# A change to a kernel

A Trainium2 kernel in raw Bass. Each change is traced through the code before it is run; then its result is given, and at the end why.

## The inputs

From the reference program:

~~~python
D_MODEL = 2048
BATCH = 1
SEQ = 256
DEPTH = 1
DEC_BATCH = 8
DEC_SEQ = 1
PAST_LEN = 256
PAGE_SIZE = 128
N_META = 16
SB_HEADS = 16
SB_HEAD_DIM = 64
D_ATTN = SB_HEADS * SB_HEAD_DIM
SB_SCALE = SB_HEAD_DIM ** -0.5
SB_BIAS_INIT = -7.0
Q_BLOCK = 128
D_CONV = D_MODEL // 2
CONV_WIDTH = 31
PEER_HEADS = 8
PEER_N_KEYS = 128
PEER_N_EXPERTS = PEER_N_KEYS * PEER_N_KEYS
PEER_QUERY_DIM = 256
PEER_HALF = PEER_QUERY_DIM // 2
PEER_TOPK = 16
PEER_TOKEN_CHUNK = 128
IN_COLS = 3 * D_ATTN + 2 * D_CONV + 2 * D_MODEL
SPLITS = (D_ATTN, 2 * D_ATTN, 3 * D_ATTN, 3 * D_ATTN + 2 * D_CONV, 3 * D_ATTN + 2 * D_CONV + D_MODEL)
RMS_EPS = 1e-6
LN_EPS = 1e-5
kernel_name = "hybrid_stickbreak_conformer_peer_step"
_drawn_inputs = setup_inputs
def setup_inputs(seed: int = 0) -> dict:
    key = jax.random.key(seed)
    ks = jax.random.split(key, 24)
    n_pages = PAST_LEN // PAGE_SIZE
    n_used = DEC_BATCH * n_pages
    n_pool = n_used + (n_used + 3) // 4
    f32 = jnp.float32
    def nrm(k, shape, scale):
        return jax.random.normal(k, shape, f32) * scale
    page_table = jax.random.permutation(ks[0], n_pool)[:n_used].reshape(DEC_BATCH, n_pages).astype(jnp.int32)
    return {
        'x_prompt': nrm(ks[1], (BATCH, SEQ, D_MODEL), 1.0),
        'x_sample': nrm(ks[2], (DEC_BATCH, DEC_SEQ, D_MODEL), 1.0),
        'cache_k': nrm(ks[3], (DEPTH, n_pool, PAGE_SIZE, SB_HEADS, SB_HEAD_DIM), 1.0),
        'cache_v': nrm(ks[4], (DEPTH, n_pool, PAGE_SIZE, SB_HEADS, SB_HEAD_DIM), 1.0),
        'state_conv': nrm(ks[5], (DEPTH, DEC_BATCH, CONV_WIDTH - 1, D_CONV), 0.5),
        'page_table': page_table,
        'meta_tokens': nrm(ks[6], (N_META, D_MODEL), 1.0),
        'norm_mix_g': 1.0 + nrm(ks[7], (DEPTH, D_MODEL), 0.02),
        'w_in': nrm(ks[8], (DEPTH, D_MODEL, IN_COLS), D_MODEL ** -0.5),
        'sb_bias': SB_BIAS_INIT + nrm(ks[22], (DEPTH, SB_HEADS), 0.1),
        'w_dw': nrm(ks[9], (DEPTH, CONV_WIDTH, D_CONV), CONV_WIDTH ** -0.5),
        'b_dw': nrm(ks[10], (DEPTH, D_CONV), 0.02),
        'conv_ln_g': 1.0 + nrm(ks[11], (DEPTH, D_CONV), 0.02),
        'conv_ln_b': nrm(ks[12], (DEPTH, D_CONV), 0.02),
        'w_branch_attn': nrm(ks[13], (DEPTH, D_ATTN, D_MODEL), D_ATTN ** -0.5),
        'w_branch_conv': nrm(ks[14], (DEPTH, D_CONV, D_MODEL), D_CONV ** -0.5),
        'w_out': nrm(ks[15], (DEPTH, D_MODEL, D_MODEL), D_MODEL ** -0.5),
        'norm_ffn_g': 1.0 + nrm(ks[16], (DEPTH, D_MODEL), 0.02),
        'w_query': nrm(ks[17], (DEPTH, D_MODEL, PEER_HEADS * PEER_QUERY_DIM), D_MODEL ** -0.5),
        'sub_keys': nrm(ks[18], (DEPTH, 2, PEER_N_KEYS, PEER_HALF), PEER_HALF ** -0.5),
        'expert_u': nrm(ks[19], (DEPTH, PEER_N_EXPERTS, D_MODEL), D_MODEL ** -0.5),
        'expert_v': nrm(ks[20], (DEPTH, PEER_N_EXPERTS, D_MODEL), 0.5 * PEER_HEADS ** -0.5),
        'norm_final_g': 1.0 + nrm(ks[21], (D_MODEL,), 0.02),
    }
def setup_inputs(seed=0):
    import zlib
    import numpy as np
    out = dict(_drawn_inputs(seed))
    spreads = {}
    factors = {'cache_k': 3.058,
     'cache_v': 2.873,
     'sb_bias': 8.0,
     'b_dw': 3.749,
     'conv_ln_g': 4.952,
     'conv_ln_b': 5.439,
     'w_branch_attn': 2.854,
     'norm_ffn_g': 4.301,
     'norm_final_g': 2.759}
    for name, (base, spread) in spreads.items():
        noise = np.random.default_rng([zlib.crc32(name.encode()), seed]).standard_normal(out[name].shape)
        drawn = base * np.exp(spread * noise) if base else spread * noise
        out[name] = __import__('jax').numpy.asarray(drawn.astype(out[name].dtype))
    for name, factor in factors.items():
        out[name] = (out[name] * factor).astype(out[name].dtype)
    return out
~~~

## The kernel

This version passes the check below. Parts that the changes do not touch are left out, as marked.

~~~python
from contextlib import ExitStack
import concourse.bass as bass
from concourse import mybir
F32 = mybir.dt.float32
F32R = mybir.dt.float32r
U32 = mybir.dt.uint32
I32 = mybir.dt.int32
ACT = mybir.ActivationFunctionType
ALU = mybir.AluOpType
AX_X = mybir.AxisListType.X
P = 128
D = 2048
KD = D // P
SEQ, DEC, META = 256, 8, 16
LIVE = SEQ + DEC
NT = LIVE + META
HEADS, HD = 16, 64
DA = HEADS * HD
KA = DA // P
# ... lines 20 to 22 left out
PAGES = 2
# ... lines 24 to 54 left out
def program(nc, ctx, weights, xT, gains, u_tiles, expert_v, v_rows, cache_k, cache_v, stateT, page_table, sb_bias,
          w_dwT, conv_vecs, sub_keysT, yT, kvT, conv_p, conv_s):
    at = {}
    base = 16512
    def place(name, offset, shape, dt=F32):
        size = 4
        for n in shape[1:]:
            size *= n
        t = nc.alloc_sbuf_tensor_at(name, shape, dt, offset=base + offset)
        at[name] = -(-(offset + size) // 32) * 32
        return t
# ... lines 66 to 68 left out
    ident = place("ident", at["lo3"], [P, P])
    ones = place("ones", at["ident"], [P, P])
    iota = place("iota", at["ones"], [P, P])
    gain = place("gain", at["iota"], [P, 3, KD])
    bias = place("bias", at["gain"], [P, HEADS])
    eps = place("eps", at["bias"], [P, 2])
    pages = place("pages", at["eps"], [P, DEC * PAGES], I32)
    page_f = place("page_f", at["pages"], [P, DEC * PAGES])
    part = place("part", at["page_f"], [P, 2])
    rows = place("rows", at["part"], [P, DEC * PAGES], I32)
    neg_tri = place("neg_tri", at["rows"], [P, P])
# ... lines 80 to 85 left out
    total = place("total", at["rows"], [P, LIVE])
    widx = place("widx", at["rows"], [P, RT, PH, PK], I32)
    ust = [place(f"ust{b}", at["total"] + 4 * TG * b, [P, TG]) for b in range(2)]
    wsum = place("wsum", at["ust1"], [P, RT, 1, PK])
    sums = place("sums", at["wsum"], [P, 2, TT, PH])
# ... lines 91 to 93 left out
    same = place("same", at["gu"], [P, TG])
    poff = place("poff", at["same"], [P, 3])
    assert at["poff"] <= early
    X = 38400
    assert early <= X
# ... lines 99 to 103 left out
    attn = place("attn", at["yc"], [P, KA, LIVE])
    qkv = place("qkv", at["attn"], [P, 3 * KA, NT])
    work = place("work", at["qkv"], [P, 4, NT])
# ... lines 107 to 112 left out
    cv = place("cv", at["h_lo"], [P, KC, PADC + META + SEQ])
# ... lines 114 to 118 left out
    qb = [place("qb0", X, [P, DA]), place("qb1", X + 11 * 1056, [P, DA])]
    prod = place("prod", at["qb0"], [P, DA])
    q8 = place("q8", at["qb0"], [DEC, DA])
    zd = place("zd", X + 8 * 1056, [P, DEC, PAGES, HEADS])
    ed = place("ed", at["zd"], [P, DEC, PAGES, HEADS])
    sd = place("sd", at["ed"], [P, DEC, PAGES, HEADS])
    assert at["sd"] <= X + 11 * 1056 and at["qb1"] <= X + 16 * 1056
    ring = place("ring", X + 16 * 1056, [P, 4, DA])
    assert at["ring"] <= Y
    GH = 4
    ZW, ZM = GH * 384, 256
    z = place("z", Y, [P, ZW + ZM])
    e = place("e", at["z"], [P, ZW + ZM])
    vn = place("vn", at["e"], [P, 2, 2, P])
    vb = place("vb", at["vn"], [GH * META, 2, P])
    assert at["vb"] <= at["x"]
    sp_hi = place("sp_hi", at["stn"], [P, ZW + ZM], F32R)
    kvbd = place("kvbd", at["sp_hi"], [P, 2 * KA, GH * META])
    selb = place("selb", at["kvbd"], [P, 7 * META])
    tri16 = place("tri16", at["selb"], [GH * META, GH * META])
# ... lines 139 to 147 stand in the diff
    tri16_r = place("tri16_r", at["selb_r"], [GH * META, GH * META], F32R)
    zeros = place("zeros", at["tri16_r"], [P, TD])
    assert at["zeros"] <= 212800
# ... lines 151 to 158 stand in the diff
    mx = [place("mx_hi", QK + 33792, [P, KD, LIVE], F32R), place("mx_lo", QK + 50688, [P, KD, LIVE], F32R)]
    t2 = place("t2", at["mx_lo"], [P, 2, LIVE])
    W2 = Y + 110592
    work2 = place("work2", W2, [P, 4, LIVE])
# ... lines 163 to 172 left out
    assert at["gat2"] <= at["scratch"]
# ... lines 174 to 194 left out
    assert Y + 4 * offs[0] <= W2
    gsel = carve(4 * PH * PK).rearrange("p (q t k) -> p q t k", q=2, t=2)
    SPARE_PAIR = spare // TD // 2
    assert offs[0] <= NK * LIVE
# ... lines 199 to 202 left out
    assert at["gidx"] <= 212800
    x2 = place("x2", X, [P, KD, LIVE])
    whl = [place(f"whl{s}", (at["scratch"], at["W"])[s], [P, 2, 2, TD], F32R) for s in range(2)]
    assert at["whl0"] <= at["chosen"] and 3 * (at["whl1"] - at["W"]) <= at["wld"] - at["W"]
# ... lines 207 to 209 left out
    assert at["half_sum"] <= at["fin_r"]
    gat = [place(f"gat{b}", at["fin_r"] + 4096 * b, [P, HALF * P]) for b in range(2)]
    assert at["gat1"] <= Y
    gat.append(gat2)
    ps = ctx.enter_context(nc.psum_tensor("ps", [P, 8, 512], F32))
# ... lines 215 to 219 left out
    q_dram = nc.dram_tensor("q_spill", [DEC, DA], F32, kind="Internal").ap()
# ... lines 221 to 265 left out
    def pe_tile(pe, i, b, rhs, n, bank=None):
# ... lines 267 to 312 left out
    def norm_scaled(src, slots, s, j, g, rs, n):
        nc.vector.scalar_tensor_tensor(out=slots[:, s, 0:n], in0=src[:, j, 0:n],
                                       scalar=gain[:, g, j:j + 1] if isinstance(j, int) else gain[:, g, bass.ds(j, 1)],
# ... lines 316 to 336 left out
    page_in = [sem(f"page_in{s}") for s in range(4)]
    page_used, zd_done, q_tr, q8_done = sem("page_used"), sem("zd_done"), sem("q_tr"), sem("q8_done")
    q_out_dram, pick_done, epad_zero = sem("q_out_dram"), sem("pick_done"), sem("epad_zero")
    qb_in = [sem("qb_in0"), sem("qb_in1")]
    vm_ready, dec_out = sem("vm_ready"), sem("dec_out")
# ... lines 342 to 348 left out
    t_added, a_ready, o_ready, o_done = sem("t_added"), sem("a_ready"), sem("o_ready"), sem("o_done")
    act_go, pe_go, dve_go = sem("act_go"), sem("pe_go"), sem("dve_go")
    NG = HEADS // GH
    NP = DEC * PAGES
# ... lines 353 to 359 left out
    PAIR_SOFT = PAIR_K + DEC
    PAIR_PAGES = PAIR_SOFT + 2
# ... lines 362 to 369 left out
        both = [fresh.pop(0)]
# ... lines 371 to 385 left out
    assert sum(TAPS_IN) >= TAPS_LEFT and len(STATE_AT) == KC
    ZCOLS = [slice(0, (ZW + ZM) // 2), slice((ZW + ZM) // 2, ZW + ZM)]
# ... lines 388 to 400 left out
    with nc.Block() as block:
        @block.sync
        def _(sp):
# ... lines 404 to 423 left out
            sp.dma_start(kvT.rearrange("(j p) t -> p j t", p=P), qkv[:, KA:3 * KA, :]).then_inc(kv_done, 16)
            stream(PAIR_V + 2, PAIR_GLU + 2)
            sp.wait_ge(conv_done, 3 * KC)
            sp.dma_start(conv_p.rearrange("(j p) t -> p j t", p=P), cv[:, :, META + SEQ:]).then_inc(kv_done, 16)
# ... lines 428 to 433 left out
        def _(pool):
# ... lines 435 to 440 left out
            nc.gpsimd.memset(ident[:], 0.0).then_inc(const_ready, 1)
# ... lines 442 to 448 left out
            nc.gpsimd.affine_select(out=ident[:], in_=ident[:], compare_op=ALU.not_equal, fill=1.0, base=0,
# ... lines 450 to 457 left out
                           allow_small_or_imprecise_dtypes=True).then_inc(const_ready, 1)
            nc.gpsimd.iota(part[:], pattern=[[0, 2]], base=0, channel_multiplier=1,
                           allow_small_or_imprecise_dtypes=True).then_inc(part_ready, 1)
            pool.wait_ge(rows_ready, 1)
# ... lines 462 to 471 stand in the diff
                page(n)
            pool.wait_ge(const_ready, 10 + KC)
            nc.gpsimd.memset(kvbd[:], 0.0).then_inc(bd_made, 1)
            nc.gpsimd.memset(selb[:], 0.0).then_inc(bd_made, 1)
            nc.gpsimd.memset(m16[:], 1.0).then_inc(bd_made, 1)
            nc.gpsimd.memset(z[:, ZW:ZW + ZM], 0.0).then_inc(bd_ready, 1)
            nc.gpsimd.memset(epad[:], 0.0).then_inc(epad_zero, 1)
            nc.gpsimd.affine_select(out=tri16[:].rearrange("p (a b) -> p a b", a=GH),
                                    in_=neg_tri[0:GH * META, 0:GH * META].rearrange("p (a b) -> p a b", a=GH),
                                    compare_op=ALU.is_ge, fill=0.0, base=META - 1, pattern=[[META, GH], [0, META]],
                                    channel_multiplier=-1).then_inc(bd_ready, 1)
            pool.wait_ge(bd_made, 3)
            nc.gpsimd.memset(selb[:, 3 * META:4 * META], -1.0).then_inc(bd_ready, 1)
            nc.gpsimd.affine_select(out=m16[:], in_=m16[:], compare_op=ALU.is_ge, fill=0.0, base=0,
                                    pattern=[[-META, GH]], channel_multiplier=1).then_inc(bd_made, 1)
            pool.wait_ge(bd_made, 4)
            nc.gpsimd.affine_select(out=m16[:], in_=m16[:], compare_op=ALU.is_ge, fill=0.0, base=META - 1,
                                    pattern=[[META, GH]], channel_multiplier=-1).then_inc(bd_ready, 1)
# ... lines 490 to 494 left out
            for n in range(4, NP + 4):
                pool.wait_ge(page_used, n - 3)
                page(n)
                if n % 2 and n < NP:
# ... lines 499 to 501 left out
            for n in range(4):
                pool.wait_ge(page_in[n], 16 * 5)
            for r in range(2):
                for odd in range(2):
                    c = 2 * META * odd + META * r
                    pool.wait_ge(bd_ready, 4 + 2 * r + odd)
                    nc.gpsimd.tensor_copy(
                        kvbd[HD * r:HD * r + HD].rearrange("p (j o) c -> p j o c", o=2)[:, :, odd, c:c + META],
                        qkv[HD * r:HD * r + HD, KA:3 * KA].rearrange("p (j o) t -> p j o t", o=2)[:, :, odd, LIVE:NT])\
                        .then_inc(bd_ready, 1)
            pool.wait_ge(bd_ready, 8)
            for n in range(NP + 4, 2 * NP):
                pool.wait_ge(page_used, n // 4 * 4)
# ... lines 515 to 519 left out
        def _(act):
# ... lines 521 to 533 left out
            def copy_out(b):
                def f(i):
                    nc.scalar.copy(qkv[:, 2 * i + b, :], ps[:, b, 0:NT]).then_inc(tile_free[b], 1)
# ... lines 537 to 557 left out
            def keep_z(g):
                act.wait_ge(z_ready, 2 * (g + 1))
                for i in (0, 2, 1, 3):
                    nc.scalar.activation(main_of(z, i), main_bank(i), ACT.Identity,
                                         bias=bias[:, GH * g + i:GH * g + i + 1]).then_inc(z_kept, 1)
                act.wait_ge(last_ready, 2 * (g + 1))
                for i in (0, 2, 1, 3):
                    nc.scalar.activation(last_of(z, i), last_bank(i), ACT.Identity,
                                         bias=bias[:, GH * g + i:GH * g + i + 1]).then_inc(z_kept, 1)
# ... lines 567 to 592 left out
            for i in range(PAIR_V, PAIR_GLU):
                for r in range(4):
                    split_hi(act, 8 * i, AHEAD + r)
                    if i == PAIR_SOFT and r == 3:
                        act.wait_ge(d_vec, 1)
                        nc.scalar.activation(ed[:], zd[:], ACT.Abs).then_inc(d_act, 1)
                tile_done(act, i, 0)
                glu_gate(i)
                for r in range(4):
# ... lines 602 to 606 left out
                        act.wait_ge(d_act, 2)
                        nc.scalar.activation(ed[:], ed[:], ACT.Ln, bias=1.0).then_inc(d_act, 1)
                    if i == PAIR_PAGES and r == 0:
                        act.wait_ge(epad_zero, 1)
# ... lines 611 to 619 stand in the diff
                hi_one(t, 0)
                keep_z(g)
                hi_one(t, 1)
                abs_z(g)
# ... lines 624 to 639 left out
                nc.scalar.copy(sp_hi[:], e[:]).then_inc(sp_parts, 1)
# ... lines 641 to 654 left out
                if g == NG - 1:
# ... lines 656 to 658 left out
                    act.wait_ge(o_done, 3)
                    act.wait_ge(d_vec, 3)
                    nc.scalar.copy(at_p[0][:, 0:KA // 2], attn[:, 0:KA // 2]).then_inc(at_hi, 1)
# ... lines 662 to 664 left out
                if g == NG - 1:
                    act.wait_ge(o_done, NG + 1)
                    nc.scalar.copy(at_p[0][:, KA // 2:KA], attn[:, KA // 2:KA]).then_inc(at_hi, 1)
                out(t + 7)
        @block.tensor
        def _(pe):
            pe.sem_inc(o_done, 1)
# ... lines 672 to 691 left out
            for j in range(KA):
                m = pe.transpose(ps[0:DEC, 2 + j // 4, P * (j % 4):P * (j % 4) + P], qkv[:, j, SEQ:LIVE], ident[:])
# ... lines 694 to 699 left out
            def head(g, i):
                r, j = HD * (i % 2), 2 * g + i // 2
                return qkv[r:r + HD, j], qkv[r:r + HD, KA + j]
            def values(g):
                pe.wait_ge(o_done, g + 1)
                for blk in range(2):
                    for j in range(2):
                        m = pe.transpose(ps[:, 5, P * (2 * blk + j):P * (2 * blk + j) + P], qkv[:, 2 * KA + 2 * g + j, P * blk:P * blk + P],
                                         ident[:])
                m.then_inc(vt_ready, 1)
                for j in range(2):
                    pe.transpose(ps[0:GH * META, 7, ZM + P * j:ZM + P * j + P], kvbd[:, KA + 2 * g + j, :],
                                 ident[:])
            def scores(g):
                for i in range(GH):
                    q, k = head(g, i)
                    m = pe.matmul(main_bank(i), k[:, 0:P], q[:, 0:SEQ], start=True, stop=True)
# ... lines 717 to 720 left out
                for i in range(GH):
                    q, k = head(g, i)
                    m = pe.matmul(last_bank(i), k[:, P:SEQ], q[:, P:SEQ], start=True, stop=True)
# ... lines 724 to 731 stand in the diff
                pe.wait_ge(sp_parts, 3 * (g + 1))
                for b in range(2):
                    o = ps[:, 2 + b, :]
# ... lines 735 to 741 left out
                for n in range(2):
                    m = pe.matmul(ps[:, 4, :], neg_tri_r[:], parts[n][:, 1024:ZW], start=n == 0, stop=n == 1)
                m.then_inc(t_ready, 1)
                o = ps[0:GH * META, 7, 0:ZM]
                for n in range(2):
                    pe.matmul(o, tri16_r[:], parts[n][0:GH * META, ZW:], start=n == 0, stop=False)
                for i in range(GH):
                    mine = selb_r[:, META * (3 - i):META * (7 - i)]
                    for n in range(2):
                        pe.matmul(o, mine, main_of(parts[n], i), start=False, stop=False)
                    for n in range(2):
                        m = pe.matmul(o[:, P:256], mine, last_of(parts[n], i), start=False,
                                      stop=i == GH - 1 and n == 1)
                m.then_inc(tm_ready, 1)
            def outputs(g):
# ... lines 757 to 767 stand in the diff
                                      start=False, stop=True, skip_group_check=True)
                m.then_inc(o_ready, 1)
            def suffix_decode():
                pe.wait_ge(d_vec, 2)
                pe.matmul(ps[:, 6, 0:256], neg_tri[:], sd[:], start=True, stop=False)
                pe.matmul(ps[:, 6, 0:256].rearrange("p (b g h) -> p b g h", b=DEC, g=PAGES)[:, :, 0, :], neg_ones[:],
                          sd[:, :, 1, :], start=False, stop=True).then_inc(d_pe, 1)
            def page_outputs(q):
                for s in range(4):
# ... lines 777 to 791 stand in the diff
                    pe.wait_ge(tile_free[b], i + 1)
                    pe_tile(pe, i, b, h, NT)
                if i == PAIR_PAGES - 1:
                    suffix_decode()
                if i == PAIR_PAGES:
# ... lines 797 to 805 stand in the diff
            for t in range(GATE_TILES):
                gate_tile(t)
                if t in T_AFTER:
                    suffix_sums(T_AFTER.index(t))
# ... lines 810 to 817 left out
        def _(dve):
# ... lines 819 to 830 left out
            def q_out(t):
                tile_done(dve, t // 2, t % 2)
                bank = t if t < 4 else t % 2
                nc.vector.scalar_tensor_tensor(out=qkv[:, t, 0:LIVE], in0=ps[:, bank, 0:LIVE], scalar=HD ** -0.5,
# ... lines 835 to 876 left out
            nc.vector.tensor_scalar(rows[:], page_f[:], float(P), part[:, 0:1], ALU.mult,
                                    ALU.add).then_inc(rows_ready, 1)
            four(split_lo, dve, PAIR_Q, 0)
            dve.wait_ge(q_tr, 1)
# ... lines 881 to 894 stand in the diff
                if 2 * b + g:
                    dve.wait_ge(zd_done, 2 * b + g)
                nc.vector.tensor_tensor(prod[:], ring[:, 2 * (b % 2) + g, :], qb[b % 2][:], ALU.mult)\
                    .then_inc(page_used, 1)
            def page_sums(b, g):
# ... lines 900 to 909 stand in the diff
                tile_done(dve, i, 1)
                dve.wait_ge(tile_free[0], i + 2)
                nc.vector.tensor_tensor(cv[:, c, PADC + META:], ps[:, 1, 0:SEQ], sg[:, 0:SEQ], ALU.mult)\
                    .then_inc(conv_done, 1)
                nc.vector.tensor_tensor(cv[:, c, PADC:PADC + META], ps[:, 1, LIVE:NT], sg[:, LIVE:NT], ALU.mult)\
                    .then_inc(conv_done, 1)
                nc.vector.tensor_tensor(stn[:, c, :], ps[:, 1, SEQ:LIVE], sg[:, SEQ:LIVE], ALU.mult)\
# ... lines 917 to 920 left out
            def first_tap(c):
                nc.vector.tensor_scalar(yc[:, c, 0:SEQ], cv[:, c, META:META + SEQ], dw[:, c, 0:1],
                                        cvec[:, 0, c:c + 1], ALU.mult, ALU.add).then_inc(tap_done, 1)
            def tap(j, k):
                return nc.vector.scalar_tensor_tensor(out=yc[:, j, 0:SEQ], in0=cv[:, j, k + META:k + META + SEQ],
                                                      scalar=dw[:, j, k:k + 1], in1=yc[:, j, 0:SEQ],
# ... lines 927 to 936 left out
            for i in range(PAIR_K, PAIR_GLU):
                b = i - PAIR_K
                for k in range(8):
# ... lines 940 to 943 left out
                    if 0 <= last < NP and k % 4 == 1:
                        page_sums(last // PAGES, last % PAGES)
                    if i == PAIR_SOFT and k == 2:
                        dve.wait_ge(zd_done, NP)
                        vchain(nc.vector.tensor_tensor(zd[:], zd[:], spread(spread(bias[:], 1, PAGES), 1, DEC),
                                                       ALU.add))
                        vwait(dve)
                        nc.vector.tensor_scalar(sd[:], zd[:], 0.0, None, ALU.max).then_inc(d_vec, 1)
# ... lines 952 to 955 left out
                    if i == PAIR_SOFT + 1 and k == 4:
# ... lines 957 to 961 left out
                        vchain(nc.vector.tensor_tensor(bm4[:], bias[0:GH * META].rearrange("p (g i) -> p g i", i=GH),
                                                       spread(m16[:], 1, NG), ALU.mult))
                        vwait(dve)
                        vchain(nc.vector.tensor_reduce(bm[:], bm4[:], AX_X, ALU.add))
                    if i == PAIR_PAGES and k == 1:
# ... lines 967 to 976 stand in the diff
                if i >= PAIR_V:
                    glu_out(i - PAIR_V)
            def lo_one(t, r):
                split_lo(dve, 8 * (PAIR_GLU + t // 2), 4 * (t % 2) + AHEAD + r)
# ... lines 981 to 986 left out
            def state_conv(js):
                for j in js:
# ... lines 989 to 991 left out
                    vchain(nc.vector.tensor_reduce(yc[:, j, SEQ:LIVE], stp[:], AX_X, ALU.add))
                    vwait(dve)
            def state_newest():
                dve.sem_inc(st_free, 1)
                for j in range(KC):
                    vchain(nc.vector.scalar_tensor_tensor(out=yc[:, j, SEQ:LIVE], in0=stn[:, j, :],
                                                          scalar=dw[:, j, PADC:TAPS], in1=yc[:, j, SEQ:LIVE],
                                                          op0=ALU.mult, op1=ALU.add))
                vwait(dve)
                vchain(nc.vector.tensor_tensor(yc[:, :, SEQ:LIVE], yc[:, :, SEQ:LIVE], spread(cvec[:, 0, :], 2, DEC),
                                               ALU.add))
            def keep_values(g):
                dve.wait_ge(zm_ready, g + 1)
                nc.vector.tensor_scalar(z[0:GH * META, ZW:], ps[0:GH * META, 7, 0:ZM], bm[:, g:g + 1], None,
                                        ALU.add).then_inc(z_masked, 1)
                nc.vector.tensor_copy(vb[:].rearrange("p j n -> p (j n)"), ps[0:GH * META, 7, ZM:2 * ZM])\
                    .then_inc(vn_ready, 1)
            def mask_z(g):
                for n, c in ((GH, z[:, 0:1024].rearrange("p (i c) -> p i c", i=GH)[:, :, 0:P]),
                             (2 * GH, z[:, 1024:ZW].rearrange("p (i c) -> p i c", i=GH))):
                    dve.wait_ge(z_kept, 2 * GH * g + n)
                    nc.vector.tensor_tensor(c, c, spread(pen[:], 1, GH), ALU.add).then_inc(z_masked, 1)
# ... lines 1014 to 1018 left out
            def softplus_lo(g, part_of):
                dve.wait_ge(sp_parts, 3 * g + 1)
                cols = ZCOLS[part_of]
                nc.vector.tensor_tensor(sp_lo[:, cols], e[:, cols], sp_hi[:, cols].bitcast(F32),
                                        ALU.subtract).then_inc(sp_parts, 1)
            def add_sums(g):
                zh = z[:, 0:ZW].rearrange("p (i c) -> p i c", i=3)
                dve.wait_ge(t_ready, g + 1)
                nc.vector.tensor_tensor(zh, ps[:, 2:5, :], zh, ALU.add).then_inc(t_added, 1)
                dve.wait_ge(tm_ready, g + 1)
                nc.vector.tensor_tensor(z[0:GH * META, ZW:], ps[0:GH * META, 7, 0:ZM], z[0:GH * META, ZW:],
# ... lines 1030 to 1039 stand in the diff
                taps = list(taps_of(t))
                if t - 1 in T_AFTER:
                    g = T_AFTER.index(t - 1)
                    lo_one(t, 0)
# ... lines 1044 to 1050 left out
                elif t - 1 in Z_AFTER or t - 1 in O_AFTER:
# ... lines 1052 to 1069 left out
                    if t == GATE_TILES - 1:
                        dve.wait_ge(at_hi, 2)
                        nc.vector.tensor_tensor(at_p[1][:, KA // 2:KA], attn[:, KA // 2:KA],
# ... lines 1073 to 1095 left out
                if t == GATE_TILES - 3:
                    dve.wait_ge(at_hi, 1)
                    nc.vector.tensor_tensor(at_p[1][:, 0:KA // 2], attn[:, 0:KA // 2],
# ... lines 1099 to 1144 left out
    def mid_scalar(act):
        def sigmoid(q):
            t = slice(SIG * q, SIG * (q + 1))
            nc.scalar.activation(gates[:, t, :], gates[:, t, :], ACT.Sigmoid).then_inc(sig_done, 1)
        sigmoid(0)
        for m in range(32):
# ... lines 1151 to 1168 left out
            if m in (23, 25):
                js = slice(KC // 2 * ((m - 23) // 2), KC // 2 * ((m - 23) // 2 + 1))
                act.wait_ge(silu_done, KC)
                nc.scalar.copy(cv_p[0][:, js], yc[:, js]).then_inc(cv_hi, 1)
        with act.Fori(PAIR_CV, PAIR_BR) as i:
            for b in range(2):
# ... lines 1175 to 1177 left out
                nc.scalar.copy(mx[0][:, bass.ds(2 * n, 2), :], gates[:, bass.ds(2 * n, 2), :]).then_inc(mx_hi, 1)
        with act.Fori(PAIR_BR, PAIR_OUT) as i:
            for b in range(2):
# ... lines 1181 to 1184 left out
                nc.scalar.activation(raw2[0][:, t, :], x[:, t, 0:LIVE], ACT.Copy, scale=gain[:, 1, bass.ds(t, 1)])\
# ... lines 1186 to 1242 left out
        def query_tile(i, b, at=3):
# ... lines 1244 to 1264 left out
    def mid_vector(dve):
        for m in range(32):
# ... lines 1267 to 1280 left out
            if m in (24, 26):
                js = slice(KC // 2 * ((m - 24) // 2), KC // 2 * ((m - 24) // 2 + 1))
# ... lines 1283 to 1294 left out
        with dve.Fori(PAIR_CV, PAIR_BR) as i:
            for b in range(2):
# ... lines 1297 to 1299 left out
                nc.vector.tensor_tensor(t2[:], gates[:, bass.ds(2 * n + KD, 2), :], ps[:, 2 * b:2 * b + 2, 0:LIVE],
                                        ALU.mult).then_inc(t1_done, 1)
                dve.wait_ge(t1_done, n + 1)
                nc.vector.tensor_tensor(gates[:, bass.ds(2 * n, 2), :], gates[:, bass.ds(2 * n, 2), :], t2[:],
# ... lines 1304 to 1306 left out
                nc.vector.tensor_tensor(mx[1][:, bass.ds(2 * n, 2), :], gates[:, bass.ds(2 * n, 2), :],
                                        mx[0][:, bass.ds(2 * n, 2), :].bitcast(F32), ALU.subtract)\
                    .then_inc(mx_lo, 2)
        dve.wait_ge(x_back, 16)
        with dve.Fori(PAIR_BR, PAIR_OUT) as i:
            for b in range(2):
# ... lines 1313 to 1321 left out
                nc.vector.scalar_tensor_tensor(out=raw2[1][:, t, :], in0=x[:, t, 0:LIVE],
                                               scalar=gain[:, 1, bass.ds(t, 1)],
# ... lines 1324 to 1326 left out
        def query_out(i, b):
            tile_done(dve, i, b)
            head = i - PAIR_OUT if isinstance(i, int) else bass.ds(i - PAIR_OUT, 1)
            nc.vector.tensor_tensor(qdec[:, b, head, :], ps[:, b, SEQ:LIVE],
                                    rstd2[:, SEQ:LIVE] if isinstance(i, int) else rstd2[:, SEQ:LIVE].unsqueeze(1),
                                    ALU.mult).then_inc(dec_query, 1)
            nc.vector.tensor_tensor(qry[:, b, 0:SEQ], ps[:, b, 0:SEQ], rstd2[:, 0:SEQ], ALU.mult)\
# ... lines 1334 to 1396 left out
    assert CHUNKS - UP_CHUNKS == FIRST and 4 * (LATE - FIRST + 4) == TG and 3 * (NK // 8) == TG and GROUPS == (16, 32)
# ... lines 1398 to 1406 left out
    assert HEAD_SPLITS % 4 == 0 and PAIR_S[-1] == PAIR_R and PAIR_R + 5 - PAIR_QRY <= SPARE_PAIR
    def bank(j):
        return (j + 2) % 8
    def gather_rows(n):
# ... lines 1411 to 1413 left out
        nc.gpsimd.indirect_dma_start(gat[row_slot(n)][:], None, v_rows,
                                     bass.IndirectOffsetOnAxis(ap=index, axis=0)).then_inc(gat_in[row_slot(n)], 16)
    def halves(eng, w_part, split, between, after_pass):
        def half(p, i, k, last=2):
# ... lines 1418 to 1423 left out
        for p in range(2):
            if p == 0:
                with eng.Fori(0, FIRST) as i:
                    for k in range(8):
                        half(0, i, k)
                for first, last in ((FIRST, SECOND), (SECOND, LATE)):
                    between(0, None, None)
                    with eng.Fori(first, last) as i:
                        for k in range(8):
                            half(0, i, k)
            else:
                for k in range(8):
                    half(1, 0, k)
                with eng.Fori(1, LATE) as i:
                    for k in range(8):
                        half(1, i, k)
            for i in range(LATE, NK // 8):
                for k in range(8):
                    if p == 0 or i < NK // 8 - 1 or k < 6:
                        half(p, i, k)
                    elif k == 6:
                        half(p, i, k, 1)
            after_pass(p)
    def chunk(i, k):
        n = 8 * i + k
        return bass.ds(n % NK if isinstance(i, int) else n, 2)
    def experts_sync(sp):
# ... lines 1451 to 1453 left out
        def cells_in(m, h):
            sp.dma_start(wld[:, h], w_dram[bass.ds(4 * m, 4)].rearrange("n p t -> p n t")).then_inc(w_in[h], 16)
# ... lines 1456 to 1471 left out
        for hd in range(PH):
            at_h, at_k = slice(DEC * hd, DEC * hd + DEC), slice(PK * hd, PK * hd + PK)
# ... lines 1474 to 1477 left out
        for g, n in enumerate(GROUPS):
            rows_of = slice(G_FIRST[g], G_FIRST[g] + n)
# ... lines 1480 to 1523 left out
        for first, last in ((1, CHUNKS - UP_CHUNKS - 1), (CHUNKS - UP_CHUNKS - 1, NK // 8 - 1)):
            with sp.Fori(first, last) as i:
# ... lines 1526 to 1531 left out
                sp.dma_start(x2[:, bass.ds(i, 1)], x2_dram[:, bass.ds(i, 1)]).then_inc(x2_in, 16)
# ... lines 1533 to 1540 left out
    def experts_gpsimd(pool):
# ... lines 1542 to 1547 left out
        def add_cells(hd, t, k):
            n = P if t == 0 else TD - P
            nc.gpsimd.indirect_dma_start(w_cells, bass.IndirectOffsetOnAxis(ap=widx[0:n, t, hd, k:k + 1], axis=0),
# ... lines 1551 to 1564 left out
        def gather_u(j):
            nc.gpsimd.indirect_dma_start(gu[:, j:j + 1], None, u_rows,
                                         bass.IndirectOffsetOnAxis(ap=gidx[:, 0, j:j + 1], axis=0))\
# ... lines 1568 to 1587 left out
    def experts_scalar(act):
        def gelu(i, b):
            n = 2 * (i - PAIR_QRY) + b
            nc.scalar.activation(W[:, bass.ds(n, 1), :], ps[:, b:b + 1, 0:TD], ACT.Gelu_apprx_tanh)
# ... lines 1592 to 1649 left out
    def experts_vector(dve):
# ... lines 1651 to 1661 left out
        def top16(rows, tiles, scores, out, q0, base):
# ... lines 1663 to 1674 left out
            for t in range(tiles):
                for q in range(2):
                    part_, v, ix = scores[rows, t, q, :], top1[rows, t, q, :], idx1[rows, t, q, :]
# ... lines 1678 to 1682 left out
            ts = slice(0, tiles)
            c, m = cand[rows, ts], eq[rows, ts]
            step(nc.vector.tensor_tensor(c, spread(top1[rows, ts, 0, :], 3, PK), spread(top1[rows, ts, 1, :], 2, PK),
                                         ALU.add))
            step(nc.vector.tensor_copy(idx1f[rows, ts], idx1[rows, ts].bitcast(U32)))
            for t in range(tiles):
                part_, v, ix = cand[rows, t].rearrange("p a b -> p (a b)"), top2[rows, t], pos2[rows, t]
# ... lines 1690 to 1701 left out
            step(nc.vector.tensor_scalar(pab[rows, 0, ts].bitcast(U32), pos2[rows, ts].bitcast(U32), 4, None,
                                         ALU.logical_shift_right))
            step(nc.vector.tensor_scalar(pab[rows, 1, ts].bitcast(U32), pos2[rows, ts].bitcast(U32), 15, None,
                                         ALU.bitwise_and))
            after()
            for q in range(2):
                step(nc.vector.tensor_copy(pabf[rows, q, ts], pab[rows, q, ts].bitcast(U32)))
            step(nc.vector.tensor_copy(out(2), top2[rows, ts].rearrange("p t (o k) -> p t o k", o=1)))
            for q in range(2):
                lo_next(q0)
                after()
                ranks = spread(spread(iota[rows, 0:PK], 1, PK), 1, tiles)
                step(nc.vector.tensor_tensor(m, spread(pabf[rows, q, ts], 3, PK), ranks, ALU.is_equal))
# ... lines 1715 to 1729 left out
        def soft_second(b):
            w, total_w, back = weights_of(b)
            dve.wait_ge(soft_act, b + 1)
            nc.vector.tensor_reduce(total_w, w, AX_X, ALU.add).then_inc(soft, 1)
# ... lines 1734 to 1782 left out
        def sel_from_choices():
# ... lines 1784 to 1788 left out
            nc.vector.tensor_reduce(poff[:, 1:2], mod8, AX_X, ALU.add).then_inc(sel_seen, 1)
# ... lines 1790 to 1929 left out
    def experts_tensor(pe):
# ... lines 1931 to 1933 left out
        def f(c, k, r, start, stop, again=False):
# ... lines 1935 to 1946 left out
            for j in range(QT):
                m = pe.matmul(ps[:, bank(QT * r + j), 0:TD], b[:, j], whl[k // 2 % 2][:, k % 2, 0], start=False, stop=stop,
                              skip_group_check=True)
# ... lines 1950 to 1998 left out
def build(nc, arrays):
    args = {}
    for name, v in arrays.items():
        args[name] = nc.dram_tensor(name, v.shape, mybir.dt.from_np(v.dtype), kind="ExternalInput").ap()
    rows = args["expert_v"].rearrange("r (h d) -> (r h) d", h=2)
    args["expert_v"] = args["expert_v"].rearrange("(a n) (h d) -> h n a d", a=NK, h=2)
    outs = {"yT": (P, KD, LIVE), "kvT": (2 * DA, NT), "conv_p": (DC, TAPS - 1), "conv_s": (P, KC, DEC, TAPS - 1)}
    for name, shape in outs.items():
        args[name] = nc.dram_tensor(name, shape, F32, kind="ExternalOutput").ap()
# ... lines 2008 to 2058 left out
~~~

## The check

Each version is built for the chip and then run in the instruction-level simulator with its race detector on. The run must end, and the outputs must be finite and agree with the reference within bounds. A version can fail by a data race, a semaphore race, a deadlock, NaN or inf, wrong values, a read of memory that it has not written, or a refusal by the build. The simulator fills memory that was never written with NaN and refuses most reads of bytes that still belong to an earlier tile.

## Change 1, to the kernel above

~~~diff
--- before.py
+++ after.py
@@ -139,9 +139,8 @@
     m16 = place("m16", at["tri16"], [GH * META, GH])
     bm4 = place("bm4", at["m16"], [GH * META, HEADS // GH, GH])
     bm = place("bm", at["bm4"], [GH * META, HEADS // GH])
-    heads8 = place("heads8", at["bm"], [P, 2, 2, 2])
-    sel = place("sel", at["heads8"], [P, 2, 2])
-    mk16 = place("mk16", at["sel"], [P, HEADS])
+    heads8 = place("heads8", at["bm"], [P, DEC])
+    mk16 = place("mk16", at["heads8"], [P, HEADS])
     neg_tri_r = place("neg_tri_r", at["mk16"], [P, P], F32R)
     neg_ones_r = place("neg_ones_r", at["neg_tri_r"], [P, P], F32R)
     selb_r = place("selb_r", at["neg_ones_r"], [P, 7 * META], F32R)
@@ -151,8 +150,8 @@
     sp_lo = place("sp_lo", at["qkv"], [P, ZW + ZM], F32R)
     assert at["sp_lo"] <= Z
     epad = place("epad", at["stn"], [P, DEC * PAGES, 32])
-    vm = [place("vm0", at["epad"], [P, DA]), place("vm1", at["z"], [P, DA])]
-    assert at["vm0"] <= at["sp_hi"] and at["vm1"] <= at["e"]
+    vm = place("vm", at["epad"], [P, DA])
+    assert at["vm"] <= at["sp_hi"]
     QK = at["attn"]
     at_p = [place("at_hi", QK, [P, KA, LIVE], F32R), place("at_lo", QK + 8448, [P, KA, LIVE], F32R)]
     cv_p = [place("cv_hi", QK + 16896, [P, KC, LIVE], F32R), place("cv_lo", QK + 25344, [P, KC, LIVE], F32R)]
@@ -462,10 +461,10 @@
             pool.wait_ge(tile_free[0], PAIR_Q + 1)
             pool.wait_ge(tile_free[1], PAIR_Q + 1)
             def page(n):
-                cache = cache_k if n < NP else cache_v
+                cache, at_n = (cache_k, n) if n < NP else (cache_v, 4 * (n % 4) + (n - NP) // 4)
                 nc.gpsimd.indirect_dma_start(
                     ring[:, n % 4, :], None, cache,
-                    bass.IndirectOffsetOnAxis(ap=rows[:, n % NP:n % NP + 1], axis=0)).then_inc(page_in[n % 4], 16)
+                    bass.IndirectOffsetOnAxis(ap=rows[:, at_n:at_n + 1], axis=0)).then_inc(page_in[n % 4], 16)
             def query(b):
                 nc.gpsimd.dma_start(qb[b % 2][:], q_dram[b:b + 1, :].broadcast_to([P, DA])).then_inc(qb_in[b % 2], 16)
             for n in range(4):
@@ -611,9 +610,9 @@
                         act.wait_ge(d_vec2, 1)
                         for c in range(2):
                             nc.scalar.activation(
-                                epad[:].rearrange("p (S c s) m -> p S c s m", S=2, c=2)
-                                [:, :, c, :, HEADS * c:HEADS * c + HEADS],
-                                zd[:].rearrange("p (S c w) g h -> p S c (w g) h", S=2, c=2)[:, :, c],
+                                epad[:].rearrange("p (c g s) m -> p c g s m", c=2, g=PAGES)
+                                [:, c, :, :, HEADS * c:HEADS * c + HEADS],
+                                zd[:].rearrange("p (s c) g h -> p c g s h", c=2)[:, c],
                                 ACT.Exp).then_inc(d_act, 1)
             for g in range(NG):
                 t = Z_AFTER[g] + 1
@@ -724,8 +723,9 @@
                     if i >= 2:
                         m.then_inc(last_ready, 1)
                 for j in range(2):
-                    m = pe.matmul(ps[0:GH * META, 7, 0:ZM], kvbd[:, 2 * g + j, :], qkv[:, 2 * g + j, 0:SEQ],
-                                  start=j == 0, stop=j == 1)
+                    mine = slice(2 * META * j, 2 * META * j + 2 * META)
+                    m = pe.matmul(ps[mine, 7, 0:ZM], kvbd[:, 2 * g + j, mine], qkv[:, 2 * g + j, 0:SEQ],
+                                  start=True, stop=True)
                 m.then_inc(zm_ready, 1)
             def suffix_sums(g):
                 parts = sp_hi, sp_lo
@@ -757,11 +757,13 @@
                 pe.wait_ge(vn_ready, 2 * (g + 1))
                 pe.wait_ge(a_ready, g + 1)
                 for j in range(2):
-                    pe.matmul(ps[:, 6, 256 * j:256 * j + 256], vb[:, j, :], e[0:GH * META, ZW:], start=True,
-                              stop=False, skip_group_check=True)
+                    mine = slice(2 * META * j, 2 * META * j + 2 * META)
+                    pe.matmul(ps[:, 5 + j, 0:SEQ], vb[mine, j, :], e[mine, ZW:], start=True, stop=False,
+                              skip_group_check=True)
+                for j in range(2):
                     for r in range(2):
                         i = 2 * j + r
-                        o = ps[HD * r:HD * r + HD, 6, 256 * j:256 * j + 256]
+                        o = ps[HD * r:HD * r + HD, 5 + j, 0:SEQ]
                         pe.matmul(o, vn[:, 0, j, HD * r:HD * r + HD], main_of(e, i), start=False,
                                   stop=False, skip_group_check=True)
                         m = pe.matmul(o[:, P:256], vn[:, 1, j, HD * r:HD * r + HD], last_of(e, i),
@@ -777,15 +779,15 @@
                     pe.wait_ge(page_in[s], 16 * (4 + q + 1))
                 for half in range(2):
                     for s in range(4):
-                        m = pe.matmul(ps[32 * s:32 * s + 32, 2 + 2 * (q // 2) + half, :], epad[:, 4 * q + s, :],
-                                      ring[:, s, 512 * half:512 * half + 512], start=q % 2 == 0, stop=q % 2 == 1)
+                        m = pe.matmul(ps[32 * s:32 * s + 32, 2 + half, :], epad[:, 4 * q + s, :],
+                                      ring[:, s, 512 * half:512 * half + 512], start=q == 0, stop=q == 3)
                         if half:
                             m.then_inc(page_used, 1)
-            def pick_heads(S):
-                pe.wait_ge(vm_ready, S + 1)
+            def pick_heads():
+                pe.wait_ge(vm_ready, 1)
                 for j in range(KA):
-                    m = pe.matmul(ps[:, 6, 8 * j + 4 * S:8 * j + 4 * S + 4], vm[S][:, P * j:P * j + P],
-                                  sel[:].rearrange("p c w -> p (c w)"), start=True, stop=True)
+                    m = pe.matmul(ps[:, 6, DEC * j:DEC * j + DEC], vm[:, P * j:P * j + P], heads8[:], start=True,
+                                  stop=True)
                 m.then_inc(dec_out, 1)
             for i in range(PAIR_V, PAIR_GLU):
                 for b in range(2):
@@ -797,9 +799,8 @@
                     pe.wait_ge(d_act, 5)
                 if PAIR_PAGES <= i < PAIR_PAGES + 4:
                     page_outputs(i - PAIR_PAGES)
-            pe.wait_ge(pick_done, 4)
-            for S in range(2):
-                pick_heads(S)
+            pe.wait_ge(pick_done, 2)
+            pick_heads()
             pe.wait_ge(bd_ready, 8)
             values(0)
             scores(0)
@@ -881,14 +882,11 @@
             nc.vector.tensor_copy(q8[:], ps[0:DEC, 2:4, :].rearrange("p a b -> p (a b)")).then_inc(q8_done, 1)
             four(split_lo, dve, PAIR_Q, 1)
             dve.wait_ge(const_ready, 10 + KC)
-            nc.vector.tensor_reduce(heads8[:].rearrange("p w g c -> p (w g c)"),
-                                    ident[:].rearrange("p (b h) -> p b h", h=HEADS), AX_X, ALU.add)\
+            nc.vector.tensor_reduce(heads8[:], ident[:].rearrange("p (b h) -> p b h", h=HEADS), AX_X, ALU.add)\
                 .then_inc(pick_done, 1)
             nc.vector.tensor_reduce(mk16[:], ident[:].rearrange("p (b h) -> p h b", h=HEADS), AX_X, ALU.add)\
                 .then_inc(pick_done, 1)
             dve.wait_ge(pick_done, 2)
-            nc.vector.tensor_tensor(sel[:], heads8[:, :, 0, :].rearrange("p w c -> p c w"),
-                                    heads8[:, :, 1, :].rearrange("p w c -> p c w"), ALU.add).then_inc(pick_done, 2)
             def page_products(b, g):
                 dve.wait_ge(page_in[2 * (b % 2) + g], 16 * (b // 2) + 16)
                 dve.wait_ge(qb_in[b % 2], 16 * (b // 2) + 16)
@@ -900,10 +898,10 @@
                 dve.wait_ge(page_used, 2 * b + g + 1)
                 nc.vector.tensor_reduce(zd[:, b, g, :], prod[:].rearrange("p (h d) -> p h d", h=HEADS), AX_X,
                                         ALU.add).then_inc(zd_done, 1)
-            def page_heads(S):
-                dve.wait_ge(page_used, NP + 8 * S + 8)
-                nc.vector.tensor_tensor(vm[S][:].rearrange("p (h d) -> p h d", h=HEADS),
-                                        ps[:, 2 + 2 * S:4 + 2 * S, :].rearrange("p a (h d) -> p (a h) d", d=HD),
+            def page_heads():
+                dve.wait_ge(page_used, 2 * NP)
+                nc.vector.tensor_tensor(vm[:].rearrange("p (h d) -> p h d", h=HEADS),
+                                        ps[:, 2:4, :].rearrange("p a (h d) -> p (a h) d", d=HD),
                                         spread(mk16[:], 2, HD), ALU.mult).then_inc(vm_ready, 1)
             def glu_out(c):
                 i = PAIR_V + c
@@ -967,10 +965,8 @@
                         dve.wait_ge(d_pe, 1)
                         nc.vector.tensor_tensor(zd[:].rearrange("p b g h -> p (b g h)"), ps[:, 6, 0:256],
                                                 zd[:].rearrange("p b g h -> p (b g h)"), ALU.add).then_inc(d_vec2, 1)
-                    if i == PAIR_PAGES + 3 and k == 1:
-                        page_heads(0)
                     if i == PAIR_PAGES + 4 and k == 3:
-                        page_heads(1)
+                        page_heads()
                     if i > PAIR_V:
                         for j, tp in tap_order[i - 1 - PAIR_V][2 * k:2 * k + 2]:
                             early_tap(j, tp)
@@ -1030,10 +1026,9 @@
                                         ALU.add).then_inc(t_added, 1)
             def keep_outputs(g):
                 dve.wait_ge(o_ready, g + 1)
-                nc.vector.tensor_copy(attn[:, 2 * g:2 * g + 2, 0:SEQ],
-                                      ps[:, 6, :].rearrange("p (j t) -> p j t", j=2)).then_inc(o_done, 1)
+                nc.vector.tensor_copy(attn[:, 2 * g:2 * g + 2, 0:SEQ], ps[:, 5:7, 0:SEQ]).then_inc(o_done, 1)
             first_tap(KC - 1)
-            dve.wait_ge(dec_out, 2)
+            dve.wait_ge(dec_out, 1)
             nc.vector.tensor_copy(attn[:, :, SEQ:LIVE], ps[:, 6, 0:KA * DEC].rearrange("p (j b) -> p j b", j=KA))\
                 .then_inc(d_vec, 1)
             for t in range(GATE_TILES):
~~~

### Trace

1. The diff in order.
 - SBUF: `heads8` becomes [P, 8], `sel` goes, and `mk16` and its chain move down by 32 bytes.
 - `vm` becomes one tile after `epad`.
 - `page(n)`: new index column for value pages.
 - ACT: new `epad`/`zd` views for Exp.
 - `scores`: meta scores go to quadrants 0 and 1 of bank 7, one matmul each.
 - `outputs`: banks 5 and 6 in place of halves of bank 6, with the meta part at K=32.
 - `page_outputs`: banks 2 and 3 only, one group over q=0..3.
 - `pick_heads`: one call, rhs `heads8`. `pick_done` wait falls from 4 to 2.
 - DVE: the `sel` add goes, there is one `page_heads`, `keep_outputs` reads `ps[:, 5:7, 0:SEQ]`, and `dec_out` wait falls from 2 to 1.

2. Space. Old `heads8` took 32 bytes and `sel` 16, rounded to 32, so the chain shrinks. `epad` is 16*32*4 = 2048 bytes from `at["stn"]` and `vm` is 4096, ending at 6144. `sp_hi` is 1792*4 = 7168 from the same start, so the assert holds. The printed readers of `vm` and `heads8` all use the new form.

3. Do the value pages meet the right softmax weights? Page n = 16+4q+s lands in slot s with column `4 * (n % 4) + (n - NP) // 4` = 4s+q. `rows` columns are 2b+g, so b = 2s+q//2 and g = q%2.
 - n=16: column 0 (b=0, g=0).
 - n=21 (q=1, s=1): column 5 (b=2, g=1).
 - n=31: column 15 (b=7, g=1), in range.
 PE uses `epad[:, 4 * q + s, :]`. With c=q//2 and g=q%2, 4q+s = 8c+4g+s, exactly the `(c g s)` order. The Exp source `(s c) g h -> p c g s h` at c gives b=2s+c. Both sides are [P, 2, 4, 16]. The columns are 16c+h, so the output partition is 32s+16c+h = 16b+h. Unwritten halves of `epad` are zero from the Pool memset, awaited through `epad_zero`.

4. Is the longer accumulation sound? For each s and half, q=0 has start and q=3 has stop. Four groups share a bank, each in its own 32-partition quadrant. The Trainium skill's PSUM page says a first matmul clears the bank only on the quadrants it writes, and groups in different quadrants are independent. Between the q steps the printed PE work is tiles in banks 0 and 1. `suffix_decode` is in bank 6 and precedes them. No printed line clears banks 2 and 3 midway.

5. Counts for the pages. DVE adds 16 to `page_used`, and each q adds 4 at half=1. Page n=20 waits for 20, reached after q=0; page 28 waits for 28, after q=2. `page_in[s]` wait is 16*(4+q+1): 80 at q=0 and 128 at q=3, matching four key and q+1 value pages per slot. `page_heads` waits `2 * NP` = 32, after the last matmul. It keeps the place `i == PAIR_PAGES + 4 and k == 3` of the former second call, so its reachability is unchanged.

6. Is the head pick right? `heads8[p, b]` is the sum of `ident` over 16 columns, 1 where p//16 == b; `mk16[p, h]` is 1 where p%16 == h. `vm` at partition 16b+h keeps head h only. Its matmul has K=128, M=128, N=8 and writes columns 8j+b of bank 6. The final copy reads `(j b)` over 64 columns. Values match.

7. Signals of that chain. `pick_done` gets 1+1, and PE waits 2: both reduces are complete. `vm_ready` reaches 1 and PE waits 1. `dec_out` reaches 1 and DVE waits 1. Could `scores(0)` overwrite banks 2 and 3 while `page_heads` reads? `pick_heads` waits `vm_ready` earlier on PE, which orders it. `vm` is later covered by `sp_hi`; that copy depends on scores issued behind `pick_heads` on PE, and matmuls complete in program order.

8. Meta scores. In `kvbd[:, 2g+j]` Pool writes columns `2 * META * odd + META * r`, and odd=j, so only 32j..32j+31 are nonzero. The single matmul per j therefore gives the same rows as the old two-term sum. For j=0 the output is partitions 0-31, for j=1 32-63, both legal column tiles. The start of j=1 clears quadrant 1 only. The `kvbd` transposes in the same bank's upper columns keep their data, since only bits are cleared. The increment on j=1 covers j=0 by matmul completion order. Different column tiles may share a bank.

9. Meta values. `vb` row c of block j comes from `kvbd[:, KA+2g+j, c]`, nonzero only for c in 32j..32j+31. `vb[mine, j, :]` and `e[mine, ZW:]` both start at partition 0 or 32, legal row tiles. The two K=32 matmuls use different row tiles. Could they collide in one bank? The first writes bank 5 and the second bank 6, so they do not share one.

10. Accumulation in `outputs`. Each start covers all four quadrants of its bank, setting bits on columns 0:256. The `vn` matmuls follow with start=False on 64-partition halves and `o[:, P:256]`, all in columns whose bits are set. The second start is in the other bank and clears nothing of the first.

11. Bank 5 also holds the value transposes, all 512 columns. Is it drained before `outputs(g)`? `pe.wait_ge(vn_ready, 2 * (g + 1))` stands ahead; `keep_values` adds one of these two. The other increment is on a left-out line, presumably the `vn` copy itself. In the other direction, `values(g+1)` waits `o_done` >= g+2; the initial increment plus `keep_outputs(g)` makes g+2, after its read of both banks. For g=0: wait 1, met by the initial one; for g=3: wait 4, met by `keep_outputs(2)`. The `t` sums use banks 2 to 4, as `ps[:, 2:5, :]` shows. The bodies of `main_bank` and `last_bank` are left out, but scores drain into `z` before `a_ready`.

12. `keep_outputs` shapes: [128, 2, 256] from banks 5 and 6 to `attn[:, 2g:2g+2, 0:SEQ]`, fp32, one PSUM input. `outputs(0)` writes bank 6 after the decode copy: `keep_values(0)` comes later on DVE and feeds `vn_ready`.

13. No fault follows from the printed lines. The riskiest new access is the write of bank 5 by `outputs`, closed by the `vn_ready` wait on one side and the `o_done` wait in `values` on the other. The page permutation agrees in all three places. The forecast is a pass, with small doubt over left-out lines.

Verdict before the run: it passes the check (chance of passing: 87 in 100).

### Result

The version passed the check. It also gave the right result on a Trainium2 chip.

## Why change 1 passed

A near version failed with a data race:

~~~text
PsumBankConflict: PSUM bank conflict (core 0): PE WRITE(ps) and the earlier PE WRITE(ps) both use PSUM bank 6, partitions 0-31, and nothing orders them: the earlier instruction is PE instruction #2360 and engine PE is only synchronized with PE instructions through #2311. PSUM collision: two Tensor Engine matmuls from different row tiles (stationary operands at SBUF partitions 0 and 32, tiling mode 32x128) write the same PSUM bank quadrant (partitions 0-127 and 0-127) without ordering. The PE array runs different row tiles of one tiling mode concurrently; on trn2 this is NRT error 1004 (PSUM_COLLISION) at 4 or more fp32 columns per matmul and silently wrong sums at 1-2 columns.
[cut]
~~~

From that version to this one:

~~~diff
--- before.py
+++ after.py
@@ -759,10 +759,10 @@
                 for j in range(2):
                     mine = slice(2 * META * j, 2 * META * j + 2 * META)
-                    pe.matmul(ps[:, 6, 256 * j:256 * j + 256], vb[mine, j, :], e[mine, ZW:], start=j == 0,
-                              stop=False, skip_group_check=True)
+                    pe.matmul(ps[:, 5 + j, 0:SEQ], vb[mine, j, :], e[mine, ZW:], start=True, stop=False,
+                              skip_group_check=True)
                 for j in range(2):
                     for r in range(2):
                         i = 2 * j + r
-                        o = ps[HD * r:HD * r + HD, 6, 256 * j:256 * j + 256]
+                        o = ps[HD * r:HD * r + HD, 5 + j, 0:SEQ]
                         pe.matmul(o, vn[:, 0, j, HD * r:HD * r + HD], main_of(e, i), start=False,
                                   stop=False, skip_group_check=True)
@@ -1027,6 +1027,5 @@
             def keep_outputs(g):
                 dve.wait_ge(o_ready, g + 1)
-                nc.vector.tensor_copy(attn[:, 2 * g:2 * g + 2, 0:SEQ],
-                                      ps[:, 6, :].rearrange("p (j t) -> p j t", j=2)).then_inc(o_done, 1)
+                nc.vector.tensor_copy(attn[:, 2 * g:2 * g + 2, 0:SEQ], ps[:, 5:7, 0:SEQ]).then_inc(o_done, 1)
             first_tap(KC - 1)
             dve.wait_ge(dec_out, 1)
~~~

The place most easily broken is the K=32 meta-value pair in `outputs`. `vb[mine, j, :]` and `e[mine, ZW:]` start at partition 0 for j=0 and at 32 for j=1, so the two matmuls sit in different row tiles. Each writes all 128 output partitions. In the near version both went to `ps[:, 6, 256 * j:256 * j + 256]`. The message names exactly that: two PE writes of bank 6, stationary operands at partitions 0 and 32, tiling mode 32x128, unordered.

The rule comes from the message and from the Trainium skill's PSUM and TensorE pages: row tiles of one tiling mode run concurrently, and two of them may not write one bank and quadrant together, even at disjoint columns.

`ps[:, 5 + j, 0:SEQ]` keeps them apart: j=0 writes bank 5 and j=1 bank 6. Separate banks also let both use `start=True` without clearing each other's bits; the near version needed `start=j == 0`.

Bank 5 is shared in time with the value transposes. `pe.wait_ge(vn_ready, 2 * (g + 1))` guards it before `outputs`, though one increment is on a left-out line. `pe.wait_ge(o_done, g + 1)` in `values` guards it after `keep_outputs`. The former full-K matmuls both started at partition 0, so the row-tile clash did not exist there.

The trace in hindsight. The forecast was right. Step 9 decided it: it identified row tiles at 0 and 32 and closed the collision with banks 5 and 6. The near version's message confirms that rule. Step 10 closed the start flags correctly.

Step 11 rested on a guess about the left-out second `vn_ready` increment, and on left-out `main_bank` and `last_bank`; step 5 leaned on an unchanged position for reachability. The passing run supports these for the simulator, and the chip run gave the right result. The page permutation of step 3 (4s+q against 8c+4g+s) is confirmed by the right values.

To carry over. When a matmul over the full contraction is cut into K=32 pieces whose operands start at different partitions, check that pieces in different row tiles of one tiling mode do not write one PSUM bank and quadrant unless something orders them, since disjoint columns of one bank do not separate them.
